# A change to a kernel

A Trainium2 kernel in raw Bass. Each change is traced through the code before it is run; then its result is given, and at the end why.

## The inputs

From the reference program:

~~~python
D_MODEL = 1024
BATCH = 1
SEQ = 1024
DEPTH = 1
CONV_CH = D_MODEL // 2
CONV_WIDTH = 31
N_HEADS = 8
HEAD_DIM = 64
ATTN_WIDTH = N_HEADS * HEAD_DIM
D_FF = ((8 * D_MODEL // 3 + 255) // 256) * 256
Q_BLOCK = 128
EPS = 1e-6
COL_SIZES = (2 * CONV_CH,
             ATTN_WIDTH,
             ATTN_WIDTH,
             ATTN_WIDTH,
             N_HEADS,
             D_MODEL,
             D_MODEL)
IN_COLS = sum(COL_SIZES)
COL_SPLITS = tuple(int(s) for s in np.cumsum(COL_SIZES)[:-1])
CTX_LEN = 256
GRID_W = 64
ATTN_HEADS = 4
ATTN_HEAD_DIM = 64
ATTN_V_DIM = 2 * ATTN_HEAD_DIM
ATTN_QK_W = ATTN_HEADS * 2 * ATTN_HEAD_DIM
ATTN_V_W = ATTN_HEADS * ATTN_V_DIM
CONV_W = 512
CONV_K = 3
MIX_W = ATTN_V_W + CONV_W
PROJ_W = 2 * ATTN_QK_W + ATTN_V_W + 3 * CONV_W
ROPE_BASE = 10000.0
ROT_AXIS = ATTN_HEAD_DIM // 2
N_EXPERTS = 16
CAP_FACTOR = 2
D_EXPERT = 1024
_drawn_inputs = setup_inputs
def setup_inputs(seed=0):
    out = dict(first_inputs(seed))
    for name, value in second_inputs(seed + 1).items():
        if name != "x":
            out[name + "_2"] = value
    return out
def setup_inputs(seed=0):
    import zlib
    import numpy as np
    out = dict(_drawn_inputs(seed))
    spreads = {}
    factors = {'g_conv_ln': 3.253,
     'b_conv_ln': 3.644,
     'g_q': 5.788,
     'g_k': 4.73,
     'norm_post_ffn_2': 4.774,
     'lambda_q1_2': 3.608,
     'lambda_q2_2': 8.0,
     'lambda_k2_2': 8.0,
     'subln_g_2': 5.965}
    for name, (base, spread) in spreads.items():
        noise = np.random.default_rng([zlib.crc32(name.encode()), seed]).standard_normal(out[name].shape)
        drawn = base * np.exp(spread * noise) if base else spread * noise
        out[name] = __import__('jax').numpy.asarray(drawn.astype(out[name].dtype))
    for name, factor in factors.items():
        out[name] = (out[name] * factor).astype(out[name].dtype)
    return out
~~~

## The kernel

This version passes the check below. Parts that the changes do not touch are left out, as marked.

~~~python
from contextlib import ExitStack
import numpy as np
import concourse.bass as bass
from concourse import mybir
ALU = mybir.AluOpType
ACT = mybir.ActivationFunctionType
F32 = mybir.dt.float32
F32R = mybir.dt.float32r
U32 = mybir.dt.uint32
AX = mybir.AxisListType
P = 128
S = 1024
D = 1024
NT = S // P
# ... lines 15 to 19 left out
FF = 2816
MISC = 1720
HALVES = (slice(0, 512), slice(512, 1024))
SHARED = (
    (("cols_T", 2), ("pj_mm", 32)),
    (("n1_T", 16), ("cum_mm", 1), ("qk_T", 32), ("ga_mm", 16), ("gb_mm", 16), ("n2_T", 16), ("ffu_mm", 4),
# ... lines 26 to 28 left out
    (("at_pv", 64), ("ya_mm", 16), ("res_k", 3), ("md_T", 1), ("cx_T", 8), ("kc_mm", 4), ("n3_T", 16),
# ... lines 30 to 34 left out
    (("round", 2), ("n1_sq", 8), ("pj_v", 32), ("a2_val", 32), ("hi_hi", 32)),
    (("w_hi", 143), ("a2_exp1", 32)),
    (("n1_hi", 16), ("glu_sig", 8), ("cf", 1), ("fgT", 2), ("fg_a", 2), ("pj_sq", 32), ("a2_sq", 32), ("xm_a", 8),
     ("aff_exp", 2), ("h7_a", 1), ("e_hi", 192)),
    (("qk_ev", 32), ("a2_p", 96), ("ys", 30), ("n5_sq", 8), ("last_sq", 1)),
    (("at_exp", 64), ("ga", 16), ("gb", 16), ("ms_hi", 8), ("res_sq", 40), ("n3_hi", 16), ("c2_u", 8),
     ("a2_exp0", 32)),
    (("at_pta", 64), ("cn_hi", 8), ("n2_hi", 16), ("ffg", 4), ("vc", 4), ("qk2", 16), ("v2", 16), ("sk_hi", 24),
     ("o_hi", 8), ("o2_sq", 8), ("ex_silu", 32)),
    (("at_ot", 32), ("ln_sq", 8), ("ln_root", 2), ("os_hi", 4), ("cn", 8), ("n2_hat_a", 1),
# ... lines 45 to 51 stand in the diff
     ("mg_add", 16), ("n2_ss", 2), ("ada", 16), ("n3_ss", 2), ("n3_lo", 16), ("rp_sign", 2), ("rp_sin", 8),
     ("c2_tap", 12), ("a2_max0", 32), ("wrm", 3), ("xm_d", 8), ("hi_lo", 32), ("n5_ms", 8)),
    (("at_max", 64), ("n2_lo", 16), ("asum", 128), ("n3_ms", 2), ("n3_hat", 2), ("n3_d", 8), ("rp_cos", 8),
# ... lines 55 to 59 left out
    (("at_ptd", 32), ("ln_mul", 8), ("os_lo", 4), ("cn_lo", 8), ("mg_y", 16), ("n2_hat", 2), ("ffm", 4),
     ("xc_hat", 2), ("cx", 8), ("c2_o", 8), ("mc_lo", 4), ("sl", 1), ("lgs", 8), ("aff7", 5), ("tk", 32), ("ixf", 1),
     ("AB", 1), ("pick", 5), ("iT", 1), ("xst", 32), ("last_sum", 2), ("last_ms", 1), ("last_hat", 1),
     ("last_row", 1)),
    (("consts", 6), ("n1_inv", 8), ("zero", 1), ("qk_ones", 4), ("pj_inv", 32), ("a2_om", 32), ("anti", 2),
     ("o2_inv", 8), ("last_inv", 1)),
    (("pj_aug", 32), ("n2_inv", 2), ("xc_inv", 2), ("n3_inv", 2), ("a2_po", 64), ("n4_inv", 8), ("h7_p", 2),
# ... lines 67 to 74 left out
        self.items, self.done, self.slot, self.before, self.landed = [], [], [], [], []
# ... lines 76 to 92 left out
class Kernel:
    def __init__(self, nc, ctx, a, out):
        self.nc, self.ctx, self.a, self.out = nc, ctx, a, out
        self.pe, self.act, self.dve, self.pool, self.sp = nc.tensor, nc.scalar, nc.vector, nc.gpsimd, nc.sync
        self.sems, self.places, self.mpos = {}, {}, 0
# ... lines 98 to 101 left out
    def sem(self, name, count=None):
        chain = self.chain.get(name, ((name, 0),))
        first = chain[0][0]
        if first not in self.sems:
            self.sems[first] = self.ctx.enter_context(self.nc.semaphore(first))
        if count is None:
            return self.sems[first]
        before = [n for n, _ in chain].index(name)
        return self.sems[first], sum(c for _, c in chain[:before]) + count
# ... lines 111 to 119 left out
    def f(self, kb, *shape):
        return self.view(F32, kb, shape)
    def r(self, kb, *shape):
        return self.view(F32R, kb, shape)
    def pair(self, hi, lo, *shape):
        return self.r(hi, *shape), self.r(lo, *shape)
    def m(self, *shape):
        n = int(np.prod(shape))
        v = self.misc[:, self.mpos:self.mpos + n]
        self.mpos += n
        assert self.mpos <= MISC, self.mpos
        return v.rearrange("p (a b) -> p a b", a=shape[0]) if len(shape) == 2 else v
    def memory(self):
        nc, a, m, f = self.nc, self.a, self.m, self.f
        self.base = base = (nc.sbuf_base + 31) // 32 * 32
        self.misc = nc.alloc_sbuf_tensor_at("misc", [P, MISC], F32, offset=base + 201 * 1024)
        self.ident_r, self.mask_r = [nc.alloc_sbuf_tensor_at(f"round{j}", [P, P], F32R, offset=base + 201 * 1024 + j * P * 4)
                                     for j in (0, 3)]
        self.ident = self.ident_r[:, 0:P].bitcast(F32)
        self.ps = self.ctx.enter_context(nc.psum_tensor("ps", [P, 8, 512], F32))
# ... lines 140 to 148 left out
        self.colsA, self.colsB, self.bfb, self.gqk = m(56), m(124), m(8), m(2)
        self.ss3, self.ss, self.inv = m(8, 3), m(8), m(8)
        self.cf = m(8, 2)
        self.two_eyes = m(8)
# ... lines 153 to 159 stand in the diff
                        ("g_conv_ln", 4), ("b_conv_ln", 4), ("conv_w", 12)):
            self.where[name] = row
            row += n
# ... lines 163 to 172 stand in the diff
        self.st4, self.iv4 = [m(4), m(4)], [m(4), m(4)]
        self.nmax, self.rsum, self.rinv = [m(1), m(1)], [m(1), m(1)], [m(1), m(1)]
        self.GA, self.rs = f(64, 8, 1024), f(96, 1024)
# ... lines 176 to 179 left out
        self.X, self.MS = f(105, 8, 1024), self.pair(0, 32, 8, 1024)
# ... lines 181 to 221 left out
        self.lams, self.lt, self.lamc = f(103, 256), f(104, 128), m(8)
# ... lines 223 to 235 left out
        self.lg = self.misc[:, o + 2 * P:o + 3 * P].rearrange("p (a b) -> p a b", a=8)
# ... lines 237 to 309 left out
        self.parts = self.r(169, 3, 2048)
        last = self.r(193, 2048)
        both = [self.parts[:, s, :] for s in (1, 2, 0)] + [last]
# ... lines 313 to 343 left out
        for b, (c0, n) in enumerate(self.OUT_BLOCKS[s]):
# ... lines 345 to 394 left out
    def high(self, st, upto):
        for i in range(st.made_hi, min(upto, len(st.items))):
# ... lines 397 to 401 left out
            self.act.activation(hi, raw, ACT.Copy).then_inc(self.sem(st.name + "_hi"), 1)
        st.made_hi = max(st.made_hi, min(upto, len(st.items)))
    def low(self, st, upto):
        for i in range(st.made_lo, min(upto, len(st.items))):
            self.dve.wait_ge(*self.sem(st.name + "_hi", i + 1))
            raw, hi, lo = self.part_places(st, i)
            self.dve.tensor_tensor(lo, raw, hi.bitcast(F32), ALU.subtract).then_inc(self.sem(st.name + "_lo"), 1)
# ... lines 409 to 416 left out
    def mm(self, o, left, right, start, stop):
        return self.pe.matmul(o, left, right, start=start, stop=stop, skip_group_check=True)
# ... lines 419 to 425 left out
    def sp_front(self):
        sp, a, sem = self.sp, self.a, self.sem
# ... lines 428 to 439 left out
        sp.dma_start(self.gqk[0:64, 0:1], a["g_q"].rearrange("o d -> d o")).then_inc(sem("small"), 16)
        sp.dma_start(self.gqk[0:64, 1:2], a["g_k"].rearrange("o d -> d o")).then_inc(sem("small"), 16)
# ... lines 442 to 444 left out
        pool, sem = self.pool, self.sem
# ... lines 446 to 478 left out
    def pool_sums_make(self, m, j):
        pool, sem = self.pool, self.sem
        b11, b12, b21, b22 = [self.out_raw[j][:, 512 * b:512 * (b + 1)] for b in range(4)]
        for step in range(4):
# ... lines 483 to 487 left out
            pool.tensor_tensor(out, x, y, ALU.subtract).then_inc(sem("t_sum"), 1)
# ... lines 489 to 502 left out
    def act_rows(self):
        act, a, sem = self.act, self.a, self.sem
        vec = lambda v: v.rearrange("o (c p) -> (o c) p", p=P)
        for name in ("g_mix", "g_ffn", "norm_pre_mix_2", "norm_pre_ffn_2", "b_dw", "g_conv_ln", "b_conv_ln"):
            v = vec(a[name])
            act.dma_start(self.rows_a[self.where[name]:self.where[name] + v.shape[0], :], v).then_inc(sem("rows"), 16)
        c0 = self.where["conv_w"]
        act.dma_start(self.rows_a[c0:c0 + 12, :], a["conv_w_2"].rearrange("o w (c p) -> (o w c) p", p=P)).then_inc(
            sem("rows"), 16)
    def act_front(self):
        act, sem = self.act, self.sem
# ... lines 514 to 519 left out
        def high(n):
            half, f = n // 8, n % 8
            act.wait_ge(*sem("n1_T", n + 1))
            act.activation(self.HT[0][:, f, HALVES[half]], self.ps[:, self.n1_bank(n), :], ACT.Copy,
                           scale=self.col("g_mix", f)).then_inc(sem("n1_hi"), 1)
        act.wait_ge(*sem("consts", 6))
        act.activation(self.ident_r[:, 0:P], self.eye, ACT.Copy).then_inc(sem("round"), 1)
        act.activation(self.mask_r[:, 0:P], self.mask, ACT.Copy).then_inc(sem("round"), 1)
# ... lines 528 to 531 left out
        act.wait_ge(*sem("cols", 1))
# ... lines 533 to 540 left out
    def dve_front(self):
        dve, sem, ps = self.dve, self.sem, self.ps
# ... lines 543 to 548 left out
        def low(n):
            half, f = n // 8, n % 8
            dve.wait_ge(*sem("n1_hi", n + 1))
            dve.scalar_tensor_tensor(
                out=self.HT[1][:, f, HALVES[half]], in0=ps[:, self.n1_bank(n), :], scalar=self.col("g_mix", f),
                in1=self.HT[0][:, f, HALVES[half]].bitcast(F32), op0=ALU.mult, op1=ALU.subtract).then_inc(
# ... lines 555 to 558 left out
        dve.tensor_copy(self.colsA, ps[:, 7, 0:56]).then_inc(sem("cols"), 1)
        dve.wait_ge(*sem("cols", 1))
# ... lines 561 to 569 left out
                mean(f + 2)
        self.low(self.ws, 2)
        for f in range(8):
# ... lines 573 to 579 stand in the diff
        pe, sem, ps, ident = self.pe, self.sem, self.ps, self.ident
        def turn(i, f):
            return pe.transpose(ps[:, f, i % 4 * P:(i % 4 + 1) * P], self.xa(i)[:, f * P:(f + 1) * P], ident)
# ... lines 583 to 585 left out
        pe.wait_ge(*sem("rows", 128))
        pe.transpose(ps[:, 7, 0:56], self.rows_a[0:56, :], ident[0:56, 0:56]).then_inc(sem("cols_T"), 1)
        self.pe_keep_busy(5, 6)
        for i in range(4):
            pe.wait_ge(*sem("n1_hat", i + 1))
            if i == 0:
                pe.wait_ge(*sem("cols", 1))
# ... lines 593 to 599 left out
        pe, sem = self.pe, self.sem
# ... lines 601 to 608 left out
    def pe_glu(self):
        pe, sem = self.pe, self.sem
        for mt in range(4):
            for part in range(2):
                (w,) = self.operand(self.ws, 2 * mt + part)
                for hf in range(2):
                    n = 4 * mt + 2 * part + hf
                    if n == 7:
                        pe.wait_ge(*sem("cols", 3))
# ... lines 618 to 633 left out
    def pe_turn_taps(self):
        pe, sem, ps, ident = self.pe, self.sem, self.ps, self.ident
# ... lines 636 to 638 left out
        pe.transpose(ps[:, 7, 192:208], self.crow[0:16, :], ident[0:16, 0:16]).then_inc(sem("cols_T"), 1)
# ... lines 640 to 648 left out
    def dve_glu(self):
        for mt in range(4):
            self.low(self.ws, 2 * mt + 4)
            if mt == 1:
                self.dve.wait_ge(*self.sem("cols_T", 2))
                self.dve.tensor_copy(self.colsB, self.ps[:, 7, 64:188]).then_inc(self.sem("cols"), 1)
                self.dve.tensor_copy(self.cf.rearrange("p k r -> p r k"),
                                     self.ps[:, 7, 192:208].rearrange("p (r k) -> p r k", r=2)).then_inc(
                    self.sem("cols"), 1)
# ... lines 658 to 664 left out
        pe, sem, ps = self.pe, self.sem, self.ps
        self.operand(self.ws, 8)
        both = self.ws.hi[self.ws.slot[8]][:, 0:P].rearrange("p (k n) -> p k n", k=8)
# ... lines 668 to 674 left out
        pe, sem, ps = self.pe, self.sem, self.ps
# ... lines 676 to 681 left out
    def act_forget(self):
        act, sem = self.act, self.sem
        act.wait_ge(*sem("cols", 3))
        act.activation(self.cf, self.cf, ACT.Silu).then_inc(sem("cf"), 1)
        self.high(self.ws, self.i_pj + 3)
        for hf in range(2):
            act.wait_ge(*sem("fg_mm", hf + 1))
            act.copy(self.fgT[0:16, HALVES[hf]], self.ps[0:16, hf, :]).then_inc(sem("fgT"), 1)
        self.high(self.ws, self.i_pj + 6)
        act.wait_ge(*sem("fg_d", 3))
        act.activation(self.zb, self.zb, ACT.Exp, scale=-1.0).then_inc(sem("fg_a"), 1)
        act.wait_ge(*sem("fg_a", 1))
        act.activation(self.zb, self.zb, ACT.Ln, bias=1.0).then_inc(sem("fg_a"), 1)
    def dve_forget(self):
        dve, sem = self.dve, self.sem
        dve.wait_ge(*sem("round", 1))
        dve.tensor_tensor(self.two_eyes[0:16, :], self.ident[0:16, 0:8], self.ident[0:16, 8:16], ALU.add).then_inc(
# ... lines 699 to 710 left out
        dve.scalar_tensor_tensor(out=self.lf, in0=self.zf, scalar=0.0, in1=self.zb, op0=ALU.min,
                                 op1=ALU.subtract).then_inc(sem("fg_d"), 1)
        for i in range(1, 8):
            dve.wait_ge(*sem("fg_d", 3 + i))
            dve.tensor_tensor(self.Lp[:, i, :], self.Lp[:, i - 1, :], self.lf[:, (i - 1) * 8:i * 8],
                              ALU.add).then_inc(sem("fg_d"), 1)
    def dve_taps(self, n):
        dve, sem = self.dve, self.sem
        for k in range(self.taps, min(self.taps + n, 124)):
            tap, ct = k // 4, k % 4
            wc = self.colsB[:, (30 - tap) * 4 + ct:(30 - tap) * 4 + ct + 1]
            if tap == 0:
                dve.wait_ge(*sem("glu", 8))
                dve.wait_ge(*sem("cols", 3))
# ... lines 725 to 731 left out
                                         in1=self.CO[:, ct, tap:], op0=ALU.mult, op1=ALU.add).then_inc(
                    sem("taps"), 1)
        self.taps = min(self.taps + n, 124)
# ... lines 735 to 742 stand in the diff
        pe.wait_ge(*sem("glu", 7))
        self.mm(ps[:, 6, 0:64], self.ones, self.Lp.rearrange("p a b -> p (a b)"), True, False)
        self.mm(ps[:, 6, 0:64], self.tri, self.lf, False, True).then_inc(sem("cum_mm"), 1)
# ... lines 746 to 754 stand in the diff
    def tile_bank(self, t):
        return (5, 7)[t % 2]
# ... lines 757 to 762 left out
    def tile(self, s, back):
        n = s - back
        return (n // 16, n % 16 // 2) if n % 2 == 0 and 0 <= n < 64 else (None, None)
    def pe_attention(self):
        for s in range(71):
            g, t = self.tile(s, 3)
            if g is not None:
                self.pe_turn_qk(g, t)
            g, u = self.unit(s, 3)
            if g is not None and u % 2:
# ... lines 773 to 788 left out
            if g is not None and u >= 8:
                self.pe_turn_p(g, u, 1)
    def pe_dense(self, s, part):
        quarter = 2 * (s % 2) + part
# ... lines 793 to 796 left out
    def act_attention(self):
        for s in range(71):
# ... lines 799 to 807 left out
            if g is not None:
                self.act_squares(g, t)
            g, t = self.tile(s, 3)
            if g is not None:
                self.act_turn_qk(g, t)
            g, u = self.unit(s, 3)
            if g is not None and u % 2:
                self.act_copy_o(g, u)
            g, u = self.unit(s, 0)
            if g is not None:
                self.act_exp(g, u)
            g, u = self.unit(s, 1)
            if g is not None:
                self.act_copy_p(g, u)
            g, t = self.tile(s, 2)
            if g is not None:
# ... lines 824 to 828 left out
    def dve_attention(self):
        for s in range(71):
# ... lines 831 to 836 left out
            elif s and s % 16 == 0:
                self.low(self.ws, self.i_pj + 6 * (s // 16 + 1))
# ... lines 839 to 847 stand in the diff
            g, u = self.unit(s, 2)
            if g is not None:
                self.dve_scale(g, u)
            if tg is not None:
# ... lines 852 to 856 left out
            if g is not None and u >= 8:
                self.dve_copy_p(g, u)
            self.dve_taps(min(taps, 2))
    def pe_project(self, g, t, quarter):
        pe, sem, ps = self.pe, self.sem, self.ps
        if quarter in (0, 2):
            for q in range(3):
# ... lines 864 to 869 stand in the diff
        for k in (2 * quarter, 2 * quarter + 1):
            m = self.mm3(ps[:, self.tile_bank(t), 0:384],
# ... lines 872 to 874 left out
    def segments(self, g, t):
        return [self.ps[:, self.tile_bank(t), s * P:(s + 1) * P] for s in range(3)]
# ... lines 877 to 900 stand in the diff
    def dve_normed(self, g, t):
        dve, sem = self.dve, self.sem
        pq, pk, _ = self.segments(g, t)
        n, j = 8 * g + t, t % 2
        dve.wait_ge(*sem("pj_inv", n + 1))
        if n >= 2:
            dve.wait_ge(*sem("qk_T", n - 1))
        for q, src in ((0, pq), (1, pk)):
            m = dve.tensor_tensor(
                self.QK[j][:, 2 * q:2 * q + 2, 0:64], src.rearrange("p (h d) -> p h d", h=2),
                self.iv4[j][:, 2 * q:2 * q + 2].rearrange("p (h o) -> p h o", o=1).to_broadcast([P, 2, 64]), ALU.mult)
        m.then_inc(sem("pj_nrm"), 1)
    def pool_project(self):
        pool, sem = self.pool, self.sem
        for n in range(4 * NT):
            g, t = n // NT, n % NT
            j = t % 2
            pool.wait_ge(*sem("pj_ms", n + 1))
            if n >= 2:
# ... lines 920 to 956 stand in the diff
            pe.wait_ge(*sem("fg_d", 1))
            pe.wait_ge(*sem("glu", 6))
        for c0 in range(0, kw, 512):
# ... lines 960 to 966 stand in the diff
    def dve_largest(self, g, u):
        dve, sem = self.dve, self.sem
        dve.wait_ge(*sem("at_qk", 16 * g + u + 1))
        if u >= 2 or g:
            dve.wait_ge(*sem("at_exp", 16 * g + u - 1))
        dve.tensor_reduce(self.nmax[u % 2], self.scores_of(u)[1], AX.X, ALU.max, negate=True).then_inc(
            sem("at_max"), 1)
    def act_exp(self, g, u):
        act, sem = self.act, self.sem
# ... lines 976 to 983 left out
    def pe_turn_p(self, g, u, part):
        pe, sem, ps = self.pe, self.sem, self.ps
# ... lines 986 to 995 left out
        c0 = 4 * part
        for c in range(c0, min(i + 1, c0 + 4)):
            m = pe.transpose(ps[:, 4, (c - c0) * P:(c - c0 + 1) * P], self.PB[j][:, c * P:(c + 1) * P], self.ident)
        m.then_inc(sem("at_pTd" if part else "at_pTa"), 1)
    def act_copy_p(self, g, u):
        act, sem = self.act, self.sem
        j, w = u % 2, min(4, self.UNITS[u][0] + 1)
        act.wait_ge(*sem("at_pTa", 16 * g + u + 1))
        if u >= 2 or g:
            act.wait_ge(*sem("at_pv", 16 * g + u - 1))
        act.copy(self.PT[j][:, 0:w, :].rearrange("p a b -> p (a b)"), self.ps[:, 4, 0:w * P]).then_inc(sem("at_pta"), 1)
    def dve_copy_p(self, g, u):
        dve, sem, j = self.dve, self.sem, u % 2
        w = self.UNITS[u][0] + 1 - 4
        dve.wait_ge(*sem("at_pTd", self.wide_before(g, u + 1)))
        dve.wait_ge(*sem("at_pv", 16 * g + u - 1))
        dve.tensor_copy(self.PT[j][:, 4:4 + w, :].rearrange("p a b -> p (a b)"), self.ps[:, 4, 0:w * P]).then_inc(
            sem("at_ptd"), 1)
    def dve_inverse_sum(self, g, u):
        dve, sem, j = self.dve, self.sem, u % 2
# ... lines 1016 to 1019 left out
    def pe_values(self, g, u):
        pe, sem = self.pe, self.sem
# ... lines 1022 to 1024 left out
            pe.wait_ge(*sem("at_ptd", self.wide_before(g, u + 1)))
        pe.wait_ge(*sem("pj_v", 8 * g + i + 1))
        if u or g:
# ... lines 1028 to 1036 stand in the diff
        (i, h), pair = self.UNITS[u], 8 * g + self.UNITS[u][0]
        dve.wait_ge(*sem("at_pv", 16 * g + u + 1))
        dve.wait_ge(*sem("at_rec", 16 * g + u + 1))
        if h == 0 and pair >= 2:
            dve.wait_ge(*sem("at_oT", pair - 1))
        dve.tensor_scalar(self.OM[pair % 2][:, h * 64:(h + 1) * 64], self.ps[:, 6, 0:64], self.rinv[u % 2], None,
                          ALU.mult).then_inc(sem("at_om"), 1)
    def pe_turn_o(self, g, u):
        pe, sem = self.pe, self.sem
# ... lines 1046 to 1049 left out
        pe.transpose(self.ps[:, 6, 0:P], self.OM[pair % 2], self.ident).then_inc(sem("at_oT"), 1)
    def act_copy_o(self, g, u):
        act, sem, i = self.act, self.sem, self.UNITS[u][0]
# ... lines 1053 to 1056 left out
        act.copy(self.OT[:, g, i * P:(i + 1) * P], self.ps[:, 6, 0:P]).then_inc(sem("at_ot"), 1)
    def gate_bank(self, n):
        return (5, 7, 5)[n] if n < 3 else n % 4
    def pe_gate_tile(self, n, quarter):
        pe, sem = self.pe, self.sem
        mt, hf = n // 2, n % 2
# ... lines 1063 to 1068 stand in the diff
            pe.wait_ge(*sem("at_exp", 64))
        else:
            pe.wait_ge(*sem("ga", n - 3))
# ... lines 1072 to 1076 left out
    def act_gate_tile(self, n):
        mt, hf = n // 2, n % 2
        self.act.wait_ge(*self.sem("ga_mm", n + 1))
        self.act.wait_ge(*self.sem("at_qk", 64))
        self.act.activation(self.GA[:, mt, HALVES[hf]], self.ps[:, self.gate_bank(n), :], ACT.Sigmoid).then_inc(
            self.sem("ga"), 1)
    def pe_gate_a(self):
        pe, sem, ps = self.pe, self.sem, self.ps
        for mt in range(8):
# ... lines 1086 to 1089 left out
            if mt == 3:
# ... lines 1091 to 1094 left out
                for hf in range(2):
                    self.mm(ps[:, 4 + hf, :], self.ones, self.CA[:, 0, HALVES[hf]], True, True).then_inc(sem("ln_sum"), 1)
            if mt == 5:
                pe.wait_ge(*sem("ln_add", 6))
                for hf in range(2):
                    self.mm(ps[:, 4 + hf, :], self.ones, self.CA[:, 0, HALVES[hf]], True, True).then_inc(sem("ln_var"), 1)
    def act_gate_a(self):
        act, sem, ps = self.act, self.sem, self.ps
        act.wait_ge(*sem("at_pv", 64))
        for mt in range(8):
# ... lines 1105 to 1108 left out
            if mt == 3:
                for n in range(8):
                    hf, ct = n // 4, n % 4
                    act.wait_ge(*sem("ln_mid", n + 1))
                    act.activation(self.CA[:, ct, HALVES[hf]], self.CO[:, ct, HALVES[hf]], ACT.Square).then_inc(
# ... lines 1114 to 1121 left out
    def act_normed(self):
        act, sem = self.act, self.sem
        act.wait_ge(*sem("at_ot", 32))
        act.wait_ge(*sem("ln_var", 2))
        for c in range(4):
            act.activation(self.OTh[:, c, :], self.OT[:, c, :], ACT.Copy).then_inc(sem("os_hi"), 1)
        for n in range(8):
# ... lines 1129 to 1131 left out
            act.activation(v, v, ACT.Silu, bias=self.col("b_conv_ln", ct), scale=self.col("g_conv_ln", ct)).then_inc(
                sem("cn"), 1)
            act.wait_ge(*sem("cn", n + 1))
            act.activation(self.CNh[ct][:, HALVES[hf]], v, ACT.Copy).then_inc(sem("cn_hi"), 1)
    def dve_gate_a(self):
        dve, sem, ps = self.dve, self.sem, self.ps
        for mt in range(8):
# ... lines 1139 to 1160 left out
            if mt == 5:
                for hf in range(2):
                    r = self.rs[:, HALVES[hf]]
                    dve.wait_ge(*sem("ln_var", hf + 1))
                    if hf == 0:
                        dve.wait_ge(*sem("at_pv", 64))
# ... lines 1167 to 1173 left out
            if mt == 6:
                for c in range(4):
                    dve.wait_ge(*sem("os_hi", c + 1))
                    dve.tensor_tensor(self.OTl[:, c, :], self.OT[:, c, :], self.OTh[:, c, :].bitcast(F32),
                                      ALU.subtract).then_inc(sem("os_lo"), 1)
                for n in range(8):
                    hf, ct = n // 4, n % 4
                    dve.wait_ge(*sem("cn_hi", n + 1))
                    dve.tensor_tensor(self.CNl[ct][:, HALVES[hf]], self.CO[:, ct, HALVES[hf]],
                                      self.CNh[ct][:, HALVES[hf]].bitcast(F32), ALU.subtract).then_inc(sem("cn_lo"), 1)
    def pe_merge(self):
        pe, sem, ps = self.pe, self.sem, self.ps
# ... lines 1186 to 1219 left out
        act, sem = self.act, self.sem
# ... lines 1221 to 1232 left out
        dve, sem, ps = self.dve, self.sem, self.ps
# ... lines 1234 to 1251 left out
    def pool_residual(self):
        self.pool.wait_ge(*self.sem("ya_mm", 16))
        for i in range(NT):
            self.pool.dma_start(self.X[:, i, :], self.x_in[i * P:(i + 1) * P, :]).then_inc(self.sem(f"xr{i}"), 16)
    def act_wout(self):
        self.act.wait_ge(*self.sem("gb_mm", 16))
        for k in range(8):
            self.act.wait_ge(*self.sem("mg_add", 2 * k + 2))
            self.act.activation(self.MS[0][:, k], self.GA[:, k, :], ACT.Copy).then_inc(self.sem("ms_hi"), 1)
# ... lines 1261 to 1279 left out
    def dve_merged_low(self, ks):
        for k in ks:
            self.dve.wait_ge(*self.sem("ms_hi", k + 1))
            self.dve.tensor_tensor(self.MS[1][:, k], self.GA[:, k, :], self.MS[0][:, k].bitcast(F32),
                                   ALU.subtract).then_inc(self.sem("ms_lo"), 1)
# ... lines 1285 to 1300 left out
        (c0, n), bank = self.OUT_BLOCKS[s][b], self.out_bank(s, b, i)
# ... lines 1302 to 1313 left out
    def pe_out_wide(self, s, b, left):
        pe, sem, base = self.pe, self.sem, self.out_base(s)
        nk = self.i_out[s][b][-1][2]
        for item, k0, k1 in self.i_out[s][b]:
            (w,) = self.operand(self.ws, item)
            for i in range(NT):
                if b:
                    if k0 == 0:
                        pe.wait_ge(*sem("res", base + 8 * (b - 1) + i + 1))
# ... lines 1323 to 1338 left out
    def pe_out_narrow(self, s, b, left):
        pe, sem, base = self.pe, self.sem, self.out_base(s)
# ... lines 1341 to 1343 left out
        for i in range(NT):
            n = 8 * (b - 1) + i
            pe.wait_ge(*sem("res", base + 6 + n if n < 3 else base + 8 + n - 2))
# ... lines 1347 to 1355 left out
    def dve_norm_mean(self, tag, half, squares):
# ... lines 1357 to 1359 left out
        self.dve.tensor_reduce(self.ss[:, i0:i0 + 4], self.ss3[:, i0:i0 + 4, 0:n], AX.X, ALU.add).then_inc(
# ... lines 1361 to 1372 left out
        pe, sem = self.pe, self.sem
# ... lines 1374 to 1391 left out
        pe, sem = self.pe, self.sem
# ... lines 1393 to 1397 left out
    def act_n2_high(self, n):
        self.act.wait_ge(*self.sem("n2_T", n + 1))
        self.act.activation(self.H2[0][:, n % 8, HALVES[n // 8]], self.ps[:, self.n2_bank(n), :], ACT.Copy,
                            scale=self.col("g_ffn", n % 8)).then_inc(self.sem("n2_hi"), 1)
    def act_norm2(self, i):
        act, sem = self.act, self.sem
# ... lines 1404 to 1427 left out
    def dve_n2_low(self, n):
# ... lines 1429 to 1432 left out
        self.dve.scalar_tensor_tensor(
            out=self.H2[1][:, f, HALVES[half]], in0=self.ps[:, self.n2_bank(n), :], scalar=self.col("g_ffn", f),
            in1=self.H2[0][:, f, HALVES[half]].bitcast(F32), op0=ALU.mult, op1=ALU.subtract).then_inc(
# ... lines 1436 to 1498 left out
        before = q - (2 if half else 4)
# ... lines 1500 to 1509 left out
        sp, sem = self.sp, self.sem
# ... lines 1511 to 1518 left out
        dve, sem = self.dve, self.sem
# ... lines 1520 to 1537 left out
        pe, sem = self.pe, self.sem
# ... lines 1539 to 1547 left out
        dve, sem = self.dve, self.sem
# ... lines 1549 to 1558 left out
    def pool_norm2(self):
        pool, sem = self.pool, self.sem
        self.pool_inverse("n2", 0, 4, 1)
        for i in range(NT):
            pool.wait_ge(*sem("res", 17 + i))
            pool.dma_start(self.x1_dram[i * P:(i + 1) * P, :], self.X[:, i, :]).then_inc(sem(f"x1_kept{i // 4}"), 16)
        self.pool_inverse("n2", 4, 8, 2)
    def pool_right_whole(self, k):
        pool, sem = self.pool, self.sem
# ... lines 1568 to 1570 left out
    def act_right_whole(self, n):
        act, sem = self.act, self.sem
# ... lines 1573 to 1579 left out
        act.activation(self.bq[n % 4][1 + (n >= 12)], self.ps[:, self.n2_bank(n), :], ACT.Copy,
                       scale=self.col("g_ffn", n % 8)).then_inc(sem("bt"), 1)
    def dve_right_sums(self, k):
        dve, sem = self.dve, self.sem
# ... lines 1584 to 1586 left out
        dve.tensor_tensor(b11, b12, b11, ALU.subtract).then_inc(sem("ta"), 1)
# ... lines 1588 to 1598 left out
        act, sem = self.act, self.sem
# ... lines 1600 to 1605 left out
        dve, sem = self.dve, self.sem
# ... lines 1607 to 1610 left out
    def sp_pair(self, q):
        sp, sem = self.sp, self.sem
# ... lines 1613 to 1619 left out
        for j, place in enumerate(self.left_raw(q)):
            c0, k0 = j // 2 * FF + (q + 2) * P, j % 2 * 4
# ... lines 1622 to 1624 left out
        pool, sem = self.pool, self.sem
# ... lines 1626 to 1633 left out
        dve, sem = self.dve, self.sem
# ... lines 1635 to 1641 left out
        act, sem = self.act, self.sem
# ... lines 1643 to 1654 left out
        dve, sem = self.dve, self.sem
# ... lines 1656 to 1663 left out
        pe, sem, ps = self.pe, self.sem, self.ps
# ... lines 1665 to 1690 left out
        dve, sem = self.dve, self.sem
# ... lines 1692 to 1698 left out
        pe, sem = self.pe, self.sem
# ... lines 1700 to 1724 left out
        bank = {"1": self.bank_x, "6": self.bank_x, "5": self.bank_x, "3": self.bank_x, "2": self.bank_z,
                "7": self.bank_y, "4": self.bank_y}[m[1]](q)
# ... lines 1727 to 1735 left out
        act, sem = self.act, self.sem
# ... lines 1737 to 1762 left out
        dve, sem = self.dve, self.sem
# ... lines 1764 to 1790 left out
        dve, sem = self.dve, self.sem
# ... lines 1792 to 1813 left out
        places.update(S2=places["A11"], S3=places["A22"], S4=places["A12"])
# ... lines 1815 to 1823 left out
        pool, sem = self.pool, self.sem
# ... lines 1825 to 1902 left out
        pool, sem = self.pool, self.sem
# ... lines 1904 to 1957 left out
        sp, sem = self.sp, self.sem
# ... lines 1959 to 1981 left out
        act, sem = self.act, self.sem
# ... lines 1983 to 1994 left out
        dve, sem = self.dve, self.sem
# ... lines 1996 to 1999 left out
        pe, sem = self.pe, self.sem
# ... lines 2001 to 2008 left out
        pe, sem = self.pe, self.sem
# ... lines 2010 to 2096 left out
        pool, sem = self.pool, self.sem
# ... lines 2098 to 2122 left out
        dve, sem = self.dve, self.sem
# ... lines 2124 to 2134 left out
        dve, sem, modT = self.dve, self.sem, self.modT
# ... lines 2136 to 2139 left out
        for dst, c0 in ((self.mg, 8), (self.mgc, 24)):
# ... lines 2141 to 2159 left out
        pe, sem = self.pe, self.sem
# ... lines 2161 to 2173 left out
        dve, sem = self.dve, self.sem
# ... lines 2175 to 2187 left out
        pe, sem, ps = self.pe, self.sem, self.ps
# ... lines 2189 to 2199 left out
        pe, sem, XC = self.pe, self.sem, self.XC
# ... lines 2201 to 2212 left out
        act, sem, ps = self.act, self.sem, self.ps
# ... lines 2214 to 2225 left out
        pe, sem = self.pe, self.sem
# ... lines 2227 to 2240 left out
    def act_norm3(self):
        act, sem = self.act, self.sem
# ... lines 2243 to 2246 left out
        for n in range(1, 16, 2):
# ... lines 2248 to 2251 left out
            act.activation(self.xn_tmp[n % 4], self.ps[:, n % 4, :], ACT.Identity, bias=self.shift(0, f),
                           scale=self.mg[:, f:f + 1]).then_inc(sem("n3_a"), 1)
# ... lines 2254 to 2266 left out
        dve, sem = self.dve, self.sem
# ... lines 2268 to 2295 left out
        pool, sem = self.pool, self.sem
# ... lines 2297 to 2306 left out
        pool, sem = self.pool, self.sem
# ... lines 2308 to 2316 left out
        dve, sem = self.dve, self.sem
        dve.wait_ge(*sem("places", 48))
        dve.tensor_reduce(self.turn_sign, self.rot, AX.X, ALU.add, negate=True).then_inc(sem("rp_sign"), 1)
# ... lines 2320 to 2322 left out
        dve, sem = self.dve, self.sem
# ... lines 2324 to 2335 left out
        pe, sem, ps = self.pe, self.sem, self.ps
# ... lines 2337 to 2369 left out
        act, sem, ps = self.act, self.sem, self.ps
# ... lines 2371 to 2402 left out
        dve, sem = self.dve, self.sem
# ... lines 2404 to 2413 left out
    HIGH_AT = {2: "K1 C1", 3: "Q0", 4: "Q1", 5: "K0 C0"}, {1: "Q0", 2: "Q1", 3: "K0", 4: "C0 C1", 5: "K1"}
# ... lines 2415 to 2429 left out
        for part in parts:
# ... lines 2431 to 2433 left out
        for part in parts:
# ... lines 2435 to 2456 left out
        for part in ("K0", "C0", "C1"):
# ... lines 2458 to 2465 left out
        pe, sem, ps = self.pe, self.sem, self.ps
# ... lines 2467 to 2492 left out
        act, sem = self.act, self.sem
# ... lines 2494 to 2507 left out
        dve, sem, ps, u = self.dve, self.sem, self.ps, self.u2
# ... lines 2509 to 2542 left out
        pool, a, sem = self.pool, self.a, self.sem
# ... lines 2544 to 2559 left out
        dve, sem, lam, c, t = self.dve, self.sem, self.lams, self.lamc, self.lt
# ... lines 2561 to 2593 left out
        pe, sem = self.pe, self.sem
# ... lines 2595 to 2610 left out
        pe, sem, ps = self.pe, self.sem, self.ps
# ... lines 2612 to 2659 left out
    def act_attention2(self):
        act, sem, ps = self.act, self.sem, self.ps
# ... lines 2662 to 2699 left out
        def high_o(u):
# ... lines 2701 to 2705 left out
            act.activation(self.MX[0][:, h, i * P:(i + 1) * P], ps[:, 6 + k % 2, 0:P], ACT.Copy,
                           scale=self.subg[:, 1:2]).then_inc(sem("mx_hi"), 1)
        for u in range(n + 3):
# ... lines 2709 to 2716 left out
            for h in range(1, 4):
                parts = self.HIGH_AT[h > 1].get(u - NT * (h - 1), "").split()
# ... lines 2719 to 2736 left out
        dve, sem = self.dve, self.sem
# ... lines 2738 to 2742 left out
    def dve_attention2(self):
        dve, sem, ps = self.dve, self.sem, self.ps
# ... lines 2745 to 2761 left out
        def low_o(u):
            h, i = self.PAIRS[u]
            k = self.turn_use("o", u)
            sl = slice(i * P, (i + 1) * P)
# ... lines 2766 to 2790 left out
        pool, sem = self.pool, self.sem
# ... lines 2792 to 2807 left out
        sp, sem = self.sp, self.sem
# ... lines 2809 to 2819 left out
        pool, sem = self.pool, self.sem
# ... lines 2821 to 2862 left out
        pe, sem = self.pe, self.sem
# ... lines 2864 to 2871 left out
        pe, sem = self.pe, self.sem
# ... lines 2873 to 2898 left out
        act, sem = self.act, self.sem
# ... lines 2900 to 2921 left out
        dve, sem = self.dve, self.sem
# ... lines 2923 to 2950 left out
                dve.tensor_copy(self.shift_logits, self.ps[:, 5, 32:32 + NE]).then_inc(sem("sl"), 1)
# ... lines 2952 to 2959 left out
        dve, sem, x = self.dve, self.sem, self.scr4[i % 3]
# ... lines 2961 to 3002 left out
    def dve_affinity(self, a0, a1, ahead):
        dve, sem, n = self.dve, self.sem, a1 - a0
        lg, tag = self.lg[:, a0:a1, :], f"aff{a0}"
# ... lines 3006 to 3060 left out
    def pe_router(self):
        pe, sem, ps = self.pe, self.sem, self.ps
        pe.wait_ge(*sem("aff0", 5))
        for i in range(4):
            if i == 3:
                pe.wait_ge(*sem("aff7", 5))
            c0 = i % 3 * P
# ... lines 3068 to 3076 left out
    def act_router(self):
        act, sem = self.act, self.sem
        for tag, a0, a1 in (("aff0", 0, 7), ("aff7", 7, 8)):
            act.wait_ge(*sem(tag, 2))
            lg = self.lg[:, a0:a1, :]
# ... lines 3082 to 3575 left out
~~~

## The check

Each version is built for the chip and then run in the instruction-level simulator with its race detector on. The run must end, and the outputs must be finite and agree with the reference within bounds. A version can fail by a data race, a semaphore race, a deadlock, NaN or inf, wrong values, a read of memory that it has not written, or a refusal by the build. The simulator fills memory that was never written with NaN and refuses most reads of bytes that still belong to an earlier tile.

## Change 1, to the kernel above

~~~diff
--- before.py
+++ after.py
@@ -45,7 +45,7 @@
      ("xc_sq", 2), ("cx_hi", 8), ("kc", 4), ("n3_a", 8), ("lm_exp", 1), ("mc_hi", 4)),
     (("mx_hi", 32), ("n4_sq", 8), ("xst_hi", 32)),
     (("n1_ms", 8), ("pj_nrm", 32), ("mx_lo", 32), ("o2_norm", 8)),
-    (("cols", 3), ("cc", 2), ("pj_st", 32)),
+    (("cols", 3), ("cc", 4), ("pj_st", 32)),
     (("n1_hat", 8), ("pj_ms", 32)),
     (("w_lo", 143), ("a2_fac", 96), ("n4_ms", 8), ("hid", 32), ("out_dve", 4)),
     (("n1_lo", 16), ("glu", 8), ("fg_two", 1), ("fg_d", 11), ("taps", 124), ("ln_add", 6), ("ln_ms", 2),
@@ -153,7 +153,10 @@
         o = self.mpos
         self.row_parts = [self.misc[:, o + j * P:o + (j + 1) * P] for j in range(2)] + [self.tri, self.mask]
         self.zf, self.zb, self.lf = m(64), m(64), m(64)
-        self.Lp, self.cc, self.ncc = m(8, 8), m(8, 8), m(8, 8)
+        self.Lp = m(8, 8)
+        c0 = self.mpos - 256
+        parts = nc.alloc_sbuf_tensor_at("cparts", [P, 264], F32R, offset=base + 201 * 1024 + c0 // 8 * 32)[:, c0 % 8:]
+        self.cc, self.ncc = [parts[:, 128 * j:128 * j + 128].rearrange("p (a b) -> p a b", b=2) for j in range(2)]
         self.rows_a, self.rows_b, self.crow = f(104, P), f(104.5, P), f(105, P)
         self.where, row = {}, 0
         for name, n in (("g_mix", 8), ("g_ffn", 8), ("norm_pre_mix_2", 8), ("norm_pre_ffn_2", 8), ("b_dw", 4),
@@ -163,10 +166,12 @@
         self.HT = self.pair(0, 32, 8, 1024)
         self.CA, self.CO = f(121, 4, 1024), f(137, 4, 1024)
         self.fgT = f(105, 1024)
-        self.QT, self.KT, self.VV = f(64, 2, 1024), f(72, 2, 1024), [f(80, 8, P), f(165, 8, P)]
-        self.QK = [f(84 + 1.03125 * j, 4, 66) for j in range(2)]
-        self.SQ = [f(86.0625 + j, 256) for j in range(2)]
-        self.OM = [f(88.0625, P), m(P)]
+        self.KA, self.KB = self.r(64, 2, 1024), self.r(72, 2, 1024)
+        self.QA, self.QB = [self.r(80 + j, 2, P) for j in range(2)], [self.r(82 + j, 2, P) for j in range(2)]
+        self.VV = [f(165 + 0.5 * j, P) for j in range(8)] + [f(87.125 + 0.5 * j, P) for j in range(2)]
+        self.QK = [f(84 + 1.0625 * j, 4, 68) for j in range(2)]
+        self.SQ = f(86.125, 256)
+        self.OM = [f(88.125, P), m(P)]
         self.PB = [f(89 + 4 * j, 1024) for j in range(2)]
         self.PT = [f(97 + 4 * j, 8, P) for j in range(2)]
         self.OT = f(105, 4, 1024)
@@ -573,7 +578,7 @@
             low(8 + f)
         self.low(self.ws, 3)
         dve.wait_ge(*sem("consts", 1))
-        dve.memset(self.gqk[64:66, :], 1.0)
+        dve.memset(self.gqk[64:68, :], 1.0)
         dve.wait_ge(*sem("small", 48))
         dve.tensor_scalar(self.gqk[0:64, 0:1], self.gqk[0:64, 0:1], 0.125, None, ALU.mult)
     def pe_front(self):
@@ -735,8 +740,8 @@
     def pool_ones(self):
         self.pool.wait_ge(*self.sem("n1_T", 16))
         for j in range(2):
-            self.pool.memset(self.QK[j][:, 0:2, 64:65], 1.0).then_inc(self.sem("qk_ones"), 1)
-            self.pool.memset(self.QK[j][:, 2:4, 65:66], 1.0).then_inc(self.sem("qk_ones"), 1)
+            self.pool.memset(self.QK[j][:, 0:2, 66:68], 1.0).then_inc(self.sem("qk_ones"), 1)
+            self.pool.memset(self.QK[j][:, 2:4, 64:66], 1.0).then_inc(self.sem("qk_ones"), 1)
     def pe_cumulate(self):
         pe, sem, ps = self.pe, self.sem, self.ps
         pe.wait_ge(*sem("fg_d", 11))
@@ -746,9 +751,14 @@
     def dve_cumulate(self):
         dve, sem = self.dve, self.sem
         dve.wait_ge(*sem("cum_mm", 1))
-        dve.tensor_copy(self.cc.rearrange("p a b -> p (a b)"), self.ps[:, 6, 0:64]).then_inc(sem("cc"), 1)
-        dve.tensor_scalar(self.ncc.rearrange("p a b -> p (a b)"), self.ps[:, 6, 0:64], -1.0, None,
-                          ALU.mult).then_inc(sem("cc"), 1)
+        c = self.ps[:, 6, 0:64]
+        part = lambda x, k: x[:, :, k]
+        dve.tensor_copy(part(self.cc, 0), c).then_inc(sem("cc"), 1)
+        dve.tensor_scalar(part(self.ncc, 0), c, -1.0, None, ALU.mult).then_inc(sem("cc"), 1)
+        dve.wait_ge(*sem("cc", 2))
+        dve.tensor_tensor(part(self.cc, 1), c, part(self.cc, 0).bitcast(F32), ALU.subtract).then_inc(sem("cc"), 1)
+        dve.scalar_tensor_tensor(out=part(self.ncc, 1), in0=c, scalar=-1.0, in1=part(self.ncc, 0).bitcast(F32),
+                                 op0=ALU.mult, op1=ALU.subtract).then_inc(sem("cc"), 1)
     UNITS = [(i, h) for i in range(NT) for h in range(2)]
     def wide_before(self, g, u):
         return 8 * g + max(0, u - 8)
@@ -839,9 +849,14 @@
             tg, t = self.tile(s, 2)
             if tg is not None:
                 self.dve_mean_squares(tg, t)
+            lg, lt = self.tile(s, 3)
+            if lg is not None and (lt or not lg):
+                self.dve_low_qk(lg, lt)
             g, u = self.unit(s, 0)
             if g is not None:
                 self.dve_largest(g, u)
+            if lg and lt == 0:
+                self.dve_low_qk(lg, lt)
             g, u = self.unit(s, 1)
             if g is not None:
                 self.dve_inverse_sum(g, u)
@@ -864,6 +879,7 @@
                 self.operand(self.ws, self.i_pj + 6 * g + 3 * (quarter // 2) + q)
         if quarter == 0 and 8 * g + t >= 2:
             pe.wait_ge(*sem("qk_ev", 8 * g + t - 1))
+            pe.wait_ge(*sem("qk_lo", 8 * g + t - 1))
         elif quarter == 0:
             pe.wait_ge(*sem(("glu_sig", "glu")[t], 8))
         w = lambda k: (self.parts[:, :, k * P:(k + 1) * P], self.parts[:, :, 1024 + k * P:1024 + (k + 1) * P])
@@ -877,24 +893,25 @@
     def act_squares(self, g, t):
         act, sem = self.act, self.sem
         pq, pk, _ = self.segments(g, t)
-        n, j = 8 * g + t, t % 2
+        n = 8 * g + t
         act.wait_ge(*sem("pj_mm", n + 1))
-        if n >= 2:
-            act.wait_ge(*sem("pj_st", n - 1))
-        act.activation(self.SQ[j][:, 0:P], pq, ACT.Square)
-        act.activation(self.SQ[j][:, P:2 * P], pk, ACT.Square).then_inc(sem("pj_sq"), 1)
+        if n:
+            act.wait_ge(*sem("pj_st", n))
+        act.activation(self.SQ[:, 0:P], pq, ACT.Square)
+        act.activation(self.SQ[:, P:2 * P], pk, ACT.Square).then_inc(sem("pj_sq"), 1)
     def act_values(self, g, t):
         self.act.wait_ge(*self.sem("pj_nrm", 8 * g + t + 1))
-        if g >= 2:
-            self.act.wait_ge(*self.sem("at_pv", 16 * (g - 1)))
-        self.act.copy(self.VV[g % 2][:, t, :], self.segments(g, t)[2]).then_inc(self.sem("pj_v"), 1)
+        n = 8 * g + t
+        if n >= 10:
+            self.act.wait_ge(*self.sem("at_pv", 16 * ((n - 10) // 8 + 1)))
+        self.act.copy(self.VV[n % 10], self.segments(g, t)[2]).then_inc(self.sem("pj_v"), 1)
     def dve_mean_squares(self, g, t):
         dve, sem = self.dve, self.sem
         n, j = 8 * g + t, t % 2
         dve.wait_ge(*sem("pj_sq", n + 1))
         if n >= 2:
             dve.wait_ge(*sem("pj_inv", n - 1))
-        dve.tensor_reduce(self.st4[j], self.SQ[j].rearrange("p (h d) -> p h d", h=4), AX.X, ALU.add).then_inc(
+        dve.tensor_reduce(self.st4[j], self.SQ.rearrange("p (h d) -> p h d", h=4), AX.X, ALU.add).then_inc(
             sem("pj_st"), 1)
         dve.wait_ge(*sem("pj_st", n + 1))
         dve.tensor_scalar(self.st4[j], self.st4[j], 1.0 / 64, EPS, ALU.mult, ALU.add).then_inc(sem("pj_ms"), 1)
@@ -920,37 +937,55 @@
                 pool.wait_ge(*sem("pj_nrm", n - 1))
             pool.tensor_tensor(self.iv4[j], self.st4[j], self.nhalf[:, 0:4], ALU.pow).then_inc(sem("pj_inv"), 1)
             if n == 0:
-                pool.wait_ge(*sem("cc", 2))
+                pool.wait_ge(*sem("cc", 4))
                 pool.wait_ge(*sem("qk_ones", 4))
             if n >= 2:
                 pool.wait_ge(*sem("qk_T", n - 1))
-            heads = lambda x: x[:, t, 2 * g:2 * g + 2].rearrange("p (h o) -> p h o", o=1)
-            pool.tensor_copy(self.QK[j][:, 0:2, 65:66], heads(self.cc))
-            pool.tensor_copy(self.QK[j][:, 2:4, 64:65], heads(self.ncc)).then_inc(sem("pj_aug"), 1)
+            heads = lambda x: x[:, 8 * t + 2 * g:8 * t + 2 * g + 2, :].bitcast(F32)
+            pool.tensor_copy(self.QK[j][:, 0:2, 64:66], heads(self.cc))
+            pool.tensor_copy(self.QK[j][:, 2:4, 66:68], heads(self.ncc)).then_inc(sem("pj_aug"), 1)
     def pe_turn_qk(self, g, t):
         pe, sem, ps = self.pe, self.sem, self.ps
         pe.wait_ge(*sem("pj_v", 8 * g + t + 1))
         pe.wait_ge(*sem("pj_aug", 8 * g + t + 1))
         pe.wait_ge(*sem("pj_nrm", 8 * g + t + 1))
         for q in range(4):
-            m = pe.transpose(ps[0:66, self.tile_bank(t), q * P:(q + 1) * P], self.QK[t % 2][:, q, :], self.ident)
+            m = pe.transpose(ps[0:68, self.tile_bank(t), q * P:(q + 1) * P], self.QK[t % 2][:, q, :], self.ident)
         m.then_inc(sem("qk_T"), 1)
+    def heads_of(self, rows, t):
+        return self.ps[rows, self.tile_bank(t), :].rearrange("p (q n) -> p q n", q=4)
     def act_turn_qk(self, g, t):
-        act, sem = self.act, self.sem
-        v = self.ps[0:66, self.tile_bank(t), :].rearrange("p (q n) -> p q n", q=4)
-        sl = slice(t * P, (t + 1) * P)
-        act.wait_ge(*sem("qk_T", 8 * g + t + 1))
+        act, sem, n = self.act, self.sem, 8 * g + t
+        sl, r0, r1 = slice(t * P, (t + 1) * P), slice(0, 64), slice(64, 128)
+        act.wait_ge(*sem("qk_T", n + 1))
+        if n >= 2:
+            act.wait_ge(*sem("at_qk", 2 * n - 2))
+        act.activation(self.QB[t % 2][0:68], self.heads_of(slice(0, 68), t)[:, 0:2, :], ACT.Copy,
+                       scale=self.gqk[0:68, 0:1])
         if g:
             act.wait_ge(*sem("at_qk", 16 * g))
-        act.activation(self.QT[0:66, :, sl], v[:, 0:2, :], ACT.Copy, scale=self.gqk[0:66, 0:1])
-        act.activation(self.KT[0:66, :, sl], v[:, 2:4, :], ACT.Copy, scale=self.gqk[0:66, 1:2]).then_inc(
-            sem("qk_ev"), 1)
+        act.activation(self.KA[r0, :, sl], self.heads_of(r0, t)[:, 2:4, :], ACT.Copy,
+                       scale=self.gqk[r0, 1:2]).then_inc(sem("qk_hi"), 1)
+        act.activation(self.KB[64:68, :, sl], self.heads_of(slice(64, 68), t)[:, 2:4, :], ACT.Copy)
+        act.activation(self.QA[t % 2][r0], self.heads_of(r0, t)[:, 0:2, :], ACT.Copy, scale=self.gqk[r0, 0:1])
+        act.activation(self.KA[r1, :, sl], self.heads_of(r0, t)[:, 2:4, :], ACT.Copy,
+                       scale=self.gqk[r0, 1:2]).then_inc(sem("qk_ev"), 1)
+    def dve_low_qk(self, g, t):
+        dve, sem, n = self.dve, self.sem, 8 * g + t
+        sl, r0, r1 = slice(t * P, (t + 1) * P), slice(0, 64), slice(64, 128)
+        dve.wait_ge(*sem("qk_hi", n + 1))
+        dve.scalar_tensor_tensor(out=self.QA[t % 2][r1], in0=self.heads_of(r0, t)[:, 0:2, :], scalar=self.gqk[r0, 0:1],
+                                 in1=self.QB[t % 2][r0].bitcast(F32), op0=ALU.mult, op1=ALU.subtract)
+        dve.scalar_tensor_tensor(out=self.KB[r0, :, sl], in0=self.heads_of(r0, t)[:, 2:4, :], scalar=self.gqk[r0, 1:2],
+                                 in1=self.KA[r0, :, sl].bitcast(F32), op0=ALU.mult, op1=ALU.subtract).then_inc(
+            sem("qk_lo"), 1)
     def pe_scores(self, g, u):
         pe, sem = self.pe, self.sem
         i, h = self.UNITS[u]
         kw = (i + 1) * P
         b0, _ = self.scores_of(u)
         pe.wait_ge(*sem("qk_ev", 8 * g + i + 1))
+        pe.wait_ge(*sem("qk_lo", 8 * g + i + 1))
         if g or u >= 2:
             pe.wait_ge(*sem("at_exp", 16 * g + u - 1))
         else:
@@ -960,7 +995,8 @@
             w = min(512, kw - c0)
             diag = c0 + w == kw
             o = self.ps[:, b0 + c0 // 512, 0:w]
-            m = self.mm(o, self.QT[0:66, h, i * P:(i + 1) * P], self.KT[0:66, h, c0:c0 + w], True, not diag)
+            self.mm(o, self.QA[i % 2][:, h, :], self.KA[:, h, c0:c0 + w], True, False)
+            m = self.mm(o, self.QB[i % 2][0:68, h, :], self.KB[0:68, h, c0:c0 + w], False, not diag)
             if diag:
                 m = self.mm(o[:, w - P:w], self.ident_r[:, 0:P], self.mask_r[:, 0:P], False, True)
         m.then_inc(sem("at_qk"), 1)
@@ -1028,9 +1064,9 @@
             pe.wait_ge(*sem("at_om", 16 * g + u))
             pe.wait_ge(*sem("at_ot", (16 * g + u) // 2))
         else:
-            pe.wait_ge(*sem("cc", 2))
+            pe.wait_ge(*sem("cc", 4))
         for c in range(i + 1):
-            m = self.mm(self.ps[:, 6, 0:64], self.PT[j][:, c, :], self.VV[g % 2][:, c, h * 64:(h + 1) * 64], c == 0, c == i)
+            m = self.mm(self.ps[:, 6, 0:64], self.PT[j][:, c, :], self.VV[(8 * g + c) % 10][:, h * 64:(h + 1) * 64], c == 0, c == i)
         m.then_inc(sem("at_pv"), 1)
     def dve_scale(self, g, u):
         dve, sem = self.dve, self.sem
@@ -1063,6 +1099,7 @@
         (w,) = self.operand(self.ws, self.i_ga + mt)
         if n < 2:
             pe.wait_ge(*sem("qk_ev", 31 + n))
+            pe.wait_ge(*sem("qk_lo", 31 + n))
         elif n == 2:
             pe.wait_ge(*sem("ga", 1))
         elif n < 7:
~~~

### Trace

1. Hunks in order.
- SHARED: `cc` 2 to 4; `pj_st` is offset behind it on the `cols` semaphore.
- `cc`/`ncc` leave `m()` and become views of a new F32R tensor `cparts`, shape (64, 2) each.
- QT/KT become KA, KB, QA[2], QB[2] (F32R); VV becomes a ring of 10; QK is 4x68; SQ is single; OM[0] moves to 88.125.
- `gqk` memset rows 64:68; `pool_ones` columns move.
- `dve_cumulate` writes high and low parts.
- `dve_low_qk` is added to `dve_attention`; `qk_lo` waits in `pe_project`, `pe_scores`, `pe_gate_tile`.
- `act_squares`, `act_values`, `dve_mean_squares` follow the new SQ and VV.
- `pool_project` copies two columns; transposes fill 68 partitions.
- `act_turn_qk` has five activations and a new `qk_hi`; the scores use two matmuls.

2. Where does `cparts` lie? At that line `mpos` is 256 lower than before, because `m(8, 8), m(8, 8)` for cc and ncc (128 floats) are gone and `c0 = self.mpos - 256` steps back. The last four allocations are `zf, zb, lf` (192) and `Lp` (64), exactly 256 floats. So `parts[:, 0:256]` lies on zf, zb (cc) and lf, Lp (ncc). The rounding `c0 // 8 * 32` bytes followed by `[:, c0 % 8:]` gives the start c0; 264 columns cover up to 7 extra. Correction to the first sentence: the removal lowers later `mpos` by 128, not 256, and MISC only gains room.

3. Are zf, zb, lf, Lp dead when cc is written? `dve_cumulate` waits `cum_mm` 1, which follows both matmuls reading Lp and lf; the Trainium skill, TensorE page, states matmuls complete in program order. `pe_cumulate` first waits `fg_d` 11, the last DVE use of lf and Lp; the zf/zb read (`out=self.lf, in0=self.zf ... in1=self.zb`) precedes those in the counted `fg_d` chain. ACT's use of zb ends with `fg_a`; the DVE wait on it is left out. `row_parts` also alias these bytes; their users are left out. The two low parts read high parts after `dve.wait_ge(*sem("cc", 2))`. All 256 floats are written before `pool.wait_ge(*sem("cc", 4))`.

4. Semaphore counts. `cc` has four increments, matching the chain, so `pj_st` n becomes 3+4+n. `qk_hi` and `qk_lo` are absent from printed SHARED; `self.chain.get(name, ((name, 0),))` gives each its own semaphore with offset 0. Each is raised once per tile, 32 times, so 31+n for n=0,1 is reachable.

5. Layout in KiB. KA 64–72, KB 72–80, QA 80–82, QB 82–84, QK 84–86.125 (4·68·4 = 1088 B = 1.0625), SQ 86.125–87.125, VV[8], VV[9] 87.125–88.125, OM[0] 88.125–88.625, PB from 89. VV[0..7] 165–169, ending at `parts` (169). No overlap. VV[0..7] at 165 is now first written in g=0 rather than g=1; no printed line places another tensor there.

6. Augmented columns. Q rows 64:66 = c hi, lo; 66:68 = 1. K rows 64:66 = 1; 66:68 = −c hi, lo. The product is c_q − c_k. Index `8*t+2*g` equals the old `[t, 2g]`. The scores are QA·KA = Qhi·Khi + Qlo·Khi, and QB·KB = Qhi·Klo plus the augmentation. `gqk[64:68]` = 1 scales Q's extra rows. Every row read is written: KA 0:128, KB 0:68, QA 0:128, QB 0:68.

7. SQ single buffer: `act_squares` n waits `pj_st` n, the reduce of tile n−1. Closed by that wait. VV ring: n=10 overwrites slot 0 and waits `at_pv` 16, the end of group 0; n=17 also 16; n=18 (slot 8, old tile 8 of g=1) waits 32; n=31 overwrites tile 21 and waits 48. Timing: tile 18 is copied near step 38–39, and unit 31 finishes a few steps after it starts; `unit` is left out, but the old wait for n=16 was weaker (16), so the margin rests on that offset. With tile 16 turned at s=35 waiting `at_qk` 32, unit 31 scores by about s=35–36, and its values by about 38; no printed cycle shows.

8. QA/QB ring: n≥2 waits `at_qk` 2n−2, the scores of units 2n−4, 2n−3, which read tile n−2. DVE's write of QA[r1] follows `qk_hi` n+1, which comes after that wait on ACT. DVE's write of KB[r0] for g>0 follows `at_qk` 16g the same way. DVE reads QB written by the ACT instruction before the one carrying `qk_hi`; the Trainium skill, PSUM page, calls the ScalarE queue strict FIFO, and the increment stands on the later instruction.

9. What touches the PSUM tile bank after `qk_hi`? For tile 0, bank 5. ACT increments `qk_hi` on its second activation, then continues with three more that read `self.heads_of(..., t)`: partitions 64:68 columns 256:512, then `heads_of(r0, t)[:, 0:2, :]` (partitions 0:64, columns 0:256) and `heads_of(r0, t)[:, 2:4, :]` (partitions 0:64, columns 256:512). `dve_low_qk` has one wait, `dve.wait_ge(*sem("qk_hi", n + 1))`, then reads `heads_of(r0, t)[:, 0:2, :]` and `[:, 2:4, :]`, the same bank and quadrants 0 and 1. Does anything order the DVE reads after the last ACT reads? `qk_ev` n+1 marks them, but DVE does not wait for it. In DVE's order at s=3, `dve_low_qk(0, 0)` precedes `dve_largest` for unit 0, which would imply `qk_ev` only later. For lg>0, lt=0 it follows `dve_largest` of a unit of the previous group, whose `at_qk` does not imply `qk_ev` of this tile. ACT does not wait on `qk_lo` either. So ScalarE reads and VectorE reads of bank 5, quadrants 0–1, are unordered, and the early `qk_hi` starts them together. The Trainium skill, PSUM page, states that two engines on one bank and quadrant collide, a ScalarE read with a VectorE read included, with wrong data for the readers. By contrast `low(n)` in `dve_front` waits `n1_hi`, the only ACT read of that bank. This is a bank conflict from tile 0 on, on every tile.

10. Legality. `out=self.QA[t % 2][r1]` with inputs at partition 0, and ACT writing `KA[r1]` from PSUM rows 0:64, shift by 64 partitions, a quadrant start. In the `scalar_tensor_tensor` calls the SBUF inputs (`gqk[r0]`, `QB[r0]` or `KA[r0]`) both start at partition 0, and only `in0` is PSUM. Matmul operands start at partition 0 with 128 or 68 rows. The Trainium skill does not say that strided F32R writes such as `part(self.cc, 0)` are refused. The bank's next writer, `pe_project` n+2, waits both `qk_ev` and `qk_lo`.

11. Weighing. The data layout, counts and ring waits close. The fault shown by printed lines is step 9: unordered ACT and DVE reads of the tile bank, first at tile 0, independent of schedule. A build refusal for F32R operands or a hang from step 7 is possible but not shown. The forecast is a PSUM bank conflict reported as a data race.

Verdict before the run: it fails with a data race (chance of passing: 33 in 100).

### Result

The version failed with a data race.

~~~text
PsumBankConflict: PSUM bank conflict (core 0): DVE READ(ps) and the earlier Activation READ(ps) both use PSUM bank 5, partitions 0-31, and nothing orders them: the earlier instruction is Activation instruction #70 and engine DVE is only synchronized with Activation instructions through #67.
Prior Instruction I-16189 : ACT Activation out=[dt.float32r@r65536_2048_61_set+131072:[[2048, 64], [1024, 2], [1, 128]]] in=[dt.float32@ps_set+2816:[[4096, 64], [1, 256]], 0, dt.float32@misc_49_set+765:[[1720, 64], [1, 1]], 0] func=ActivationFunctionType.Copy  update:S[qk_ev]++1
Current Instruction I-21045 : DVE TensorScalarPtr wait:S[qk_hi]>=1 out=[dt.float32r@r81920_256_63_set+16384:[[256, 64], [1, 256]]] in=[dt.float32@ps_set+2560:[[4096, 64], [1, 256]], dt.float32@misc_49_set+764:[[1720, 64], [1, 1]], dt.float32@r83968_256_65_set:[[256, 64], [1, 256]]] op0=AluOpType.mult reverse0=False op1=AluOpType.subtract reverse1=False apply_transpose=False is_tensor_scalar_addr=False is_scalar_tensor_tensor=True is_tensor_tensor_scan=False negate_second_output=False 
~~~

## Trying a fix

Step 9 found this fault: `dve_low_qk` waits `qk_hi` >= 1, raised by Activation #67, while Activation #70, which raises `qk_ev`, still reads bank 5, partitions 0-31. The DVE wait must count `qk_ev`; `qk_hi` then has no waiter and goes.

~~~diff
--- before.py
+++ after.py
@@ -966,5 +966,5 @@
             act.wait_ge(*sem("at_qk", 16 * g))
         act.activation(self.KA[r0, :, sl], self.heads_of(r0, t)[:, 2:4, :], ACT.Copy,
-                       scale=self.gqk[r0, 1:2]).then_inc(sem("qk_hi"), 1)
+                       scale=self.gqk[r0, 1:2])
         act.activation(self.KB[64:68, :, sl], self.heads_of(slice(64, 68), t)[:, 2:4, :], ACT.Copy)
         act.activation(self.QA[t % 2][r0], self.heads_of(r0, t)[:, 0:2, :], ACT.Copy, scale=self.gqk[r0, 0:1])
@@ -974,5 +974,5 @@
         dve, sem, n = self.dve, self.sem, 8 * g + t
         sl, r0, r1 = slice(t * P, (t + 1) * P), slice(0, 64), slice(64, 128)
-        dve.wait_ge(*sem("qk_hi", n + 1))
+        dve.wait_ge(*sem("qk_ev", n + 1))
         dve.scalar_tensor_tensor(out=self.QA[t % 2][r1], in0=self.heads_of(r0, t)[:, 0:2, :], scalar=self.gqk[r0, 0:1],
                                  in1=self.QB[t % 2][r0].bitcast(F32), op0=ALU.mult, op1=ALU.subtract)
~~~

`qk_ev` stands on the last of ACT's five activations, so all ACT reads of the tile bank and the writes of QB and KA precede the DVE reads. No ACT wait lies between the old and new increment, so no cycle is added. `qk_ev` is first in its chain and reaches 32, which covers every tile. The remaining risk is a hidden second fault, such as the earlier use of the VV places at 165, whose other users are left out. Chance of passing: 75 in 100.

The patched version passed the check.

The run confirms that waiting for `qk_ev` closes the conflict and that no second fault shows in the check; the patched version was not run on a chip. It cures the fault. Of ACT's last three reads, the last two are of DVE's own quadrants and had to be ordered; the read of partitions 64:68 is in another quadrant, and only its overlap with DVE's low parts was harmless and is given up. Dropping the `qk_hi` increment was not tested alone. The forecast's doubt about 165 rested on left-out lines.

## Why change 1 failed

The rule comes from the Trainium skill, PSUM page: two engines that access one bank and quadrant at the same time collide, read against read and at disjoint columns included. The check reports such a pair when nothing orders it. A chip can be harmed too when the reads overlap: the page reports status 1004 and mostly wrong data for colliding readers. The original kernel had no DVE read after the transposes; the bank's next writer waited `qk_ev`.

The trace in hindsight. The forecast was right. Step 9 decided it, with the right bank, tile and missing wait. Step 2 opened falsely with "`mpos` is 256 lower than before"; the removal is 128 floats, corrected there. Step 7's "the old wait for n=16 was weaker (16)" holds only against the new wait of tile 18: the new wait at n=16 is 16·(6//8+1) = 16, the same. The waits differ at n=10 to 15 (none before, 16 now), n=18 to 23 (old 16, new 32) and n=26 to 31 (old 32, new 48). Step 11's "independent of schedule" holds for the check; on a chip a collision needs overlap in time. Steps 3 and 5 rested on left-out lines, step 7's timing on a guess about `unit`. The patched version keeps the `cparts` aliasing, the VV ring and the F32R operands, so those doubts close in the check.

To carry over. When a change adds an access of a second engine to a PSUM bank, list every access of the other engines to that bank and quadrant, and check that a wait orders each of them before or after the new one. Where the new access is to come after them all, the awaited increment must not stand before the last of them. Reads and disjoint columns count.
